# A change to a kernel

A Trainium2 kernel in Tile. Each change is traced through the code before it is run; then its result is given, and at the end why.

## The inputs

From the reference program:

~~~python
D_MODEL = 2048
BATCH = 1
SEQ = 256
DEPTH = 2
HEAD_DIM = 128
MIX_WIDTH = D_MODEL
GDN_HEADS = MIX_WIDTH // (2 * HEAD_DIM)
GDN_WIDTH = GDN_HEADS * HEAD_DIM
LRU_WIDTH = MIX_WIDTH - GDN_WIDTH
LRU_BLOCK = HEAD_DIM
LRU_BLOCKS = LRU_WIDTH // LRU_BLOCK
FOX_HEADS = MIX_WIDTH // (2 * HEAD_DIM)
FOX_WIDTH = FOX_HEADS * HEAD_DIM
MOBA_HEADS = (MIX_WIDTH - FOX_WIDTH) // HEAD_DIM
MOBA_WIDTH = MOBA_HEADS * HEAD_DIM
CONV_WIDTH = 4
GDN_CHUNK = 64
LRU_C = 8.0
FOX_Q_BLOCK = 128
MOBA_BLOCK = 256
MOBA_TOPK = 3
MOBA_Q_CHUNK = 16
ROPE_THETA = 500000.0
ROPE_DIM = HEAD_DIM // 4
D_FF = ((8 * D_MODEL + 3 * 256 - 1) // (3 * 256)) * 256
NORM_EPS = 1e-6
N_EVEN = (DEPTH + 1) // 2
N_ODD = DEPTH // 2
AB_SIZES = (GDN_WIDTH, GDN_WIDTH, GDN_WIDTH, GDN_WIDTH, GDN_HEADS, GDN_HEADS, LRU_WIDTH, LRU_WIDTH)
AB_IN = 4 * GDN_WIDTH + 2 * GDN_HEADS + 2 * LRU_WIDTH
CD_SIZES = (FOX_WIDTH, FOX_WIDTH, FOX_WIDTH, FOX_HEADS, MOBA_WIDTH, MOBA_WIDTH, MOBA_WIDTH)
~~~

The reference program's inputs, by name, type and shape:

~~~text
x: float32 [1, 256, 2048]
ab_norm: float32 [1, 2048]
ab_w_in: float32 [1, 2048, 6160]
ab_conv_qkv: float32 [1, 4, 3072]
ab_a_log: float32 [1, 8]
ab_dt_bias: float32 [1, 8]
ab_out_norm: float32 [1, 128]
ab_lru_conv_w: float32 [1, 4, 1024]
ab_lru_conv_b: float32 [1, 1024]
ab_lru_wa: float32 [1, 8, 128, 128]
ab_lru_ba: float32 [1, 1024]
ab_lru_wx: float32 [1, 8, 128, 128]
ab_lru_bx: float32 [1, 1024]
ab_lru_lambda: float32 [1, 1024]
ab_w_out: float32 [1, 2048, 2048]
cd_norm: float32 [1, 2048]
cd_w_in: float32 [1, 2048, 6152]
cd_f_bias: float32 [1, 8]
cd_w_out: float32 [1, 2048, 2048]
ffn_norm: float32 [2, 2048]
ffn_w_gate: float32 [2, 2048, 5632]
ffn_w_up: float32 [2, 2048, 5632]
ffn_w_down: float32 [2, 5632, 2048]
final_norm: float32 [2048]
~~~

## The kernel

This version passes the check below. Parts that the changes do not touch are left out, as marked.

~~~python
import concourse.bass as bass
from concourse import mybir
from concourse.mybir import dt
F32, F32R, I32 = dt.float32, dt.float32r, dt.int32
AF = mybir.ActivationFunctionType
ALU = mybir.AluOpType
AX = mybir.AxisListType
PSUM = bass.MemoryType.PSUM
D = 2048
T = 256
NK = D // 128
NH = 8
FF = 5632
NJ = FF // 128
NB = FF // 512
EPS = 1e-6
SCALE = 128 ** -0.5
_COLS = [("n0", 16), ("n1", 16), ("n2", 16), ("n3", 16), ("cq", 96), ("cl", 32), ("clb", 8),
         ("lba", 8), ("lbx", 8), ("lam", 8), ("on", 1), ("alog", 8), ("dtb", 8), ("fb", 8)]
COL, _o = {}, 0
for _n, _w in _COLS:
    COL[_n] = (_o, _o + _w)
    _o += _w
NCOL = _o
_TABS = [("ident", 128), ("e16", 16), ("e8", 8), ("ones", 128), ("vm", 128), ("u", 128), ("mz", 128), ("mneg", 128), ("mb", 128),
         ("ml", 32), ("i16", 16), ("half", 2)]
TAB, _o = {}, 0
for _n, _w in _TABS:
    TAB[_n] = (_o, _o + _w)
    _o += _w
NTAB = _o
NTAB0 = 280
HB = 8
class Phase:
    def tile(self, *a, **k):
        return self.pool.tile(*a, **k)
def body(tc, A, out):
    nc = tc.nc
    PE, S, V, G = nc.tensor, nc.scalar, nc.vector, nc.gpsimd
    from contextlib import ExitStack
    es = ExitStack()
    pool = lambda name, bufs, **kw: es.enter_context(tc.tile_pool(name=name, bufs=bufs, **kw))
    cst = pool("cst", 1)
    res = pool("res", 1)
    wr = pool("wr", 3)
    wh = pool("wh", 4)
    wl = pool("wl", 3)
    acc = pool("acc", 4, space=PSUM)
    msp = pool("msp", 4, space=PSUM)
    mx, ogp, fp = Phase(), Phase(), Phase()
    loads, more = [0], []
    def phase(mixer):
        st = ExitStack()
        sub = lambda name, bufs: st.enter_context(tc.tile_pool(name=name, bufs=bufs))
        ogp.pool = sub("og" if mixer else "hid", 3 if mixer else 1)
        if not mixer:
            fp.pool = sub("fp", 1)
        mx.pool = sub("mx" if mixer else "fx", 1)
        more[:] = [] if mixer else [1]
        loads[0] = -12
        return st
    def ms(shape, name):
        return msp.tile(shape, F32, tag="ms", name=name)
    h = res.tile([128, 2, D], F32, name="h")
    X = res.tile([128, NK, 2, T], F32R, name="X", tag="X")
    tab = cst.tile([128, NTAB], F32, name="tab")
    col = cst.tile([128, NCOL], F32, name="col")
    nc.scalar.dma_start(col[:, 0:16], A["col"][:, 0:16])
    wz = tab[:, 0:256]
    V.memset(wz, 0.0)
    S.activation(wz[:, 0:1], wz[:, 1:2], AF.Copy)
    Pz = ms([128, 256], "Pz")
    for _ in range(3):
        PE.matmul(Pz, wz[:, 128:256], wz[:, 0:256], start=True, stop=True)
    tb = {n: tab[:, a:b] for n, (a, b) in TAB.items()}
    cl = {n: col[:, a:b] for n, (a, b) in COL.items()}
    def rsqrt(y, x, tmp):
        V.tensor_scalar(out=tmp.bitcast(I32), in0=x.bitcast(I32), scalar1=1, scalar2=None, op0=ALU.logical_shift_right)
        V.tensor_scalar(out=y.bitcast(I32), in0=tmp.bitcast(I32), scalar1=-1, scalar2=0x5F3759DF,
                        op0=ALU.mult, op1=ALU.add)
        for _ in range(3):
            V.tensor_tensor(out=tmp, in0=y, in1=y, op=ALU.mult)
            V.scalar_tensor_tensor(out=tmp, in0=tmp, scalar=-0.5, in1=x, op0=ALU.mult, op1=ALU.mult)
            V.scalar_tensor_tensor(out=y, in0=tmp, scalar=1.5, in1=y, op0=ALU.add, op1=ALU.mult)
    def log1p_exp_negabs(y, x, n, name):
        u = mx.tile([128, n], F32, name=name + "_u", tag="sm", bufs=12)
        z = mx.tile([128, n], F32, name=name + "_z", tag="sm", bufs=12)
        z2 = mx.tile([128, n], F32, name=name + "_z2", tag="sm", bufs=12)
        V.scalar_tensor_tensor(out=u, in0=x, scalar=-1.0, in1=x, op0=ALU.mult, op1=ALU.min)
        S.activation(u, u, AF.Exp)
        yield
        V.tensor_scalar_add(z, u, 2.0)
        V.reciprocal(z, z)
        V.tensor_tensor(out=z, in0=z, in1=u, op=ALU.mult)
        V.tensor_tensor(out=z2, in0=z, in1=z, op=ALU.mult)
        V.tensor_scalar(out=y, in0=z2, scalar1=2.0 / 19, scalar2=2.0 / 17, op0=ALU.mult, op1=ALU.add)
        for c in (15, 13, 11, 9, 7, 5, 3, 1):
            V.tensor_tensor(out=y, in0=y, in1=z2, op=ALU.mult)
            V.tensor_scalar_add(y, y, 2.0 / c)
        V.tensor_tensor(out=y, in0=y, in1=z, op=ALU.mult)
    tasks, done, turns = [], set(), [1]
    count = [0]
    def start(gen, pace=2):
        if next(gen, tasks) is not tasks:
            tasks.append([count[0], gen, pace])
    def step(t):
        tasks.remove(t)
        if next(t[1], tasks) is not tasks:
            tasks.append([count[0], *t[1:]])
    def run(gen):
        while True:
            try:
                next(gen)
            except StopIteration as e:
                return e.value
    def need(what):
        while what not in done:
            step(tasks[0])
    def finish():
        while tasks:
            step(tasks[0])
    def tick():
        count[0] += 1
        n = 0
        odd = not more and count[0] % 2
        for t in list(tasks)[::turns[0]]:
            if count[0] - t[0] >= t[2] and n < (2 if more else 4) and not (odd and t[2] > 1):
                step(t)
                n += 1
    def load(src):
        loads[0] += 1
        if more and loads[0] > 0 and loads[0] % 7 in (1, 3, 5, 6):
            raw = mx.tile([128, 1024], F32, name="raw4", tag="raw4", bufs=4)
        else:
            raw = wr.tile([128, 1024], F32, name="raw")
        nc.sync.dma_start(raw, src)
        return raw
    def split(raw):
        hi = wh.tile([128, 1024], F32R, name="whi")
        lo = wl.tile([128, 1024], F32R, name="wlo")
        S.copy(hi, raw)
        V.tensor_sub(lo, raw, hi.bitcast(F32))
        return hi, lo
    def unit(src):
        return split(load(src))
    def wstat(src, wide=False, mid=None, spare=False):
        n = 2 if wide else 1
        P = ms([128, n, T], "Pw") if spare else acc.tile([128, n, T], F32, name="Pw", tag="acc")
        for u in range(2):
            hi, lo = (t.rearrange("p (k n) -> p k n", n=128) for t in unit(src[u]))
            for kk in range(8):
                k = 8 * u + kk
                if wide:
                    PE.matmul(P.rearrange("p a b -> p (a b)"), hi[:, kk], X[:, k].rearrange("p a b -> p (a b)"),
                              start=k == 0, stop=False)
                else:
                    PE.matmul(P[:, 0], hi[:, kk], X[:, k, 0], start=k == 0, stop=False)
                    PE.matmul(P[:, 0], hi[:, kk], X[:, k, 1], start=False, stop=False)
                PE.matmul(P[:, 0], lo[:, kk], X[:, k, 0], start=False, stop=k == NK - 1)
            if u == 1 and mid:
                mid()
            tick()
        return P if wide else P[:, 0]
    def first(src, n, w):
        xt = ogp.tile([128, NK, T], F32, name="xt", tag="og")
        rawb = ogp.tile([128, 4, 1024], F32, name="rawb", tag="og")
        raws = [h[:, u // 2, u % 2 * 1024:u % 2 * 1024 + 1024] for u in range(4)] + [rawb[:, u] for u in range(4)]
        Ps = [acc.tile([128, T], F32, name="Pw", tag="acc") for _ in range(n)]
        xload = lambda a, b: nc.sync.dma_start(xt[:, a:b], A["xt"][:, a:b])
        for u, raw in enumerate(raws):
            sv = src[:, 2 * u:2 * u + 2].rearrange("p k n -> p (k n)")
            if u == 0:
                for k in range(2):
                    xload(k, k + 1)
                    nc.sync.dma_start(raw[:, k * 512:k * 512 + 512], sv[:, k * 512:k * 512 + 512])
                continue
            xload(2 * u, 2 * u + 2)
            nc.sync.dma_start(raw, sv)
            if u == 5:
                nc.sync.dma_start(tab[:, 0:NTAB0], A["tab"][:, 0:NTAB0])
                nc.sync.dma_start(col[:, 16:], A["col"][:, 16:])
        for u, raw in enumerate(raws):
            hi = wh.tile([128, 1024], F32R, name="whi")
            lo = wl.tile([128, 1024], F32R, name="wlo")
            parts = [(0, 1), (1, 2)] if u == 0 else [(0, 2)]
            for a, b in parts:
                for k in range(2 * u + a, 2 * u + b):
                    S.activation(X[:, k, 0], xt[:, k], AF.Copy, scale=w[:, k:k + 1])
                    V.scalar_tensor_tensor(out=X[:, k, 1], in0=xt[:, k], scalar=w[:, k:k + 1], in1=X[:, k, 0].bitcast(F32),
                                           op0=ALU.mult, op1=ALU.subtract)
                c = slice(512 * a, 512 * b)
                S.copy(hi[:, c], raw[:, c])
                V.tensor_sub(lo[:, c], raw[:, c], hi[:, c].bitcast(F32))
                for k in range(2 * u + a, 2 * u + b):
                    for i, P in enumerate(Ps):
                        ws = slice((k % 2 * n + i) * 128, (k % 2 * n + i + 1) * 128)
                        PE.matmul(P, hi[:, ws], X[:, k, 0], start=k == 0, stop=False)
                        PE.matmul(P, hi[:, ws], X[:, k, 1], start=False, stop=False)
                        PE.matmul(P, lo[:, ws], X[:, k, 0], start=False, stop=k == NK - 1)
            if u % 2:
                tc.keep_in_program_order(S.activation(xt[:, 2 * u - 2:2 * u + 2], xt[:, 2 * u - 2:2 * u + 2], AF.Square))
        return Ps, xt
    def squares(sq):
        add = lambda a, b: V.tensor_tensor(out=sq[:, a], in0=sq[:, a], in1=sq[:, b], op=ALU.add)
        add(slice(0, 4), slice(4, 8))
        add(slice(8, 12), slice(12, 16))
        yield
        for a, n in ((8, 4), (2, 2), (1, 1)):
            add(slice(0, n), slice(a, a + n))
        yield
        P = ms([128, 2], "Prs")
        for t in range(2):
            PE.matmul(P[:, t:t + 1], sq[:, 0, t * 128:(t + 1) * 128], tb["ones"][:, 0:1], start=True, stop=True)
        rstd(P)
    def scaled(P, name, scale=1.0, tag="t1", bufs=5):
        a = mx.tile([128, T], F32, name=name, tag=tag, bufs=bufs)
        S.copy(a, P[:, 1])
        V.tensor_tensor(out=a, in0=P[:, 0], in1=a, op=ALU.add)
        if scale == 1.0:
            V.tensor_tensor(out=a, in0=a, in1=nrm["rb"], op=ALU.mult)
        else:
            V.scalar_tensor_tensor(out=a, in0=a, scalar=scale, in1=nrm["rb"], op0=ALU.mult, op1=ALU.mult)
        return a
    def xstat(xk, srcs, tail=0):
        Ps = [acc.tile([128, 512], F32, name=f"Px{t}", tag="acc") for t in range(2)]
        n = len(srcs) * 2
        held = []
        for u, src in enumerate(srcs):
            w = [t.rearrange("p (k n) -> p k n", n=512) for t in unit(src)]
            held.append((u, w))
            if u < len(srcs) - tail:
                todo, held = [(u, w, (0, 1))], []
            elif u < len(srcs) - 1:
                continue
            else:
                todo = [(*x, (t,)) for t in range(2) for x in held]
            for u1, (hi, lo), tt in todo:
                for kk in range(2):
                    k = 2 * u1 + kk
                    x = xk(k)
                    for t in tt:
                        ts = slice(t * 128, (t + 1) * 128)
                        PE.matmul(Ps[t], x[:, 0, ts], hi[:, kk], start=k == 0, stop=False)
                        PE.matmul(Ps[t], x[:, 0, ts], lo[:, kk], start=False, stop=False)
                        PE.matmul(Ps[t], x[:, 1, ts], hi[:, kk], start=False, stop=k == n - 1)
            tick()
        return Ps
    ssp = res.tile([128, 2, 4], F32, name="ssp")
    nrm = {}
    def sumsq(g, *ts):
        for t in ts or range(2):
            j = (mx.tile([128, 1024], F32, name="junk", tag="T", bufs=3)[:, 0:512] if more else
                 mx.tile([128, 512], F32, name="junk", tag="t2", bufs=4))
            S.activation(j, h[:, t, g * 512:(g + 1) * 512], AF.Square, accum_out=ssp[:, t, g:g + 1])
    def to_x(g, w, late=False):
        if late:
            yield
        for kt in range(4 * g, 4 * g + 4):
            P = ms([128, T], "Pt")
            for t in range(2):
                PE.transpose(P[:, t * 128:(t + 1) * 128], h[:, t, kt * 128:(kt + 1) * 128], tb["ident"])
            S.activation(X[:, kt, 0], P, AF.Copy, scale=w[:, kt:kt + 1])
            V.scalar_tensor_tensor(out=X[:, kt, 1], in0=P, scalar=w[:, kt:kt + 1], in1=X[:, kt, 0].bitcast(F32),
                                   op0=ALU.mult, op1=ALU.subtract)
    def rstd(P=None):
        x = mx.tile([128, 2], F32, name="rx", tag="sm", bufs=12)
        tmp = mx.tile([128, 2], F32, name="rt", tag="sm", bufs=12)
        rs = res.tile([128, 2], F32, name="rs", tag="rs", bufs=2)
        if P is None:
            V.tensor_reduce(out=x, in_=ssp, axis=AX.X, op=ALU.add)
            P = x
        V.tensor_scalar(out=x, in0=P, scalar1=1.0 / D, scalar2=EPS, op0=ALU.mult, op1=ALU.add)
        rsqrt(rs, x, tmp)
        nrm["rs"] = rs
    def rstd_rows():
        rs = nrm["rs"]
        dg = mx.tile([128, 2, 128], F32, name="dg", tag="t1", bufs=5)
        P = ms([128, 2, 128], "Prb")
        for t in range(2):
            V.tensor_scalar_mul(dg[:, t], tb["ident"], rs[:, t:t + 1])
            PE.matmul(P[:, t], tb["ones"], dg[:, t], start=True, stop=True)
        rb = res.tile([128, T], F32, name="rb", tag="rb", bufs=1)
        S.copy(rb, P.rearrange("p a b -> p (a b)"))
        nrm["rb"] = rb
    def out_proj(xk, srcs4, then=None, tail=0):
        for g in range(4):
            Ps = xstat(xk, srcs4(g), tail if g == 3 else 0)
            for t in range(2):
                hs = h[:, t, g * 512:(g + 1) * 512]
                V.tensor_tensor(out=hs, in0=Ps[t], in1=hs, op=ALU.add)
            if then:
                then(g)
    def norm_then(w):
        def f(g):
            sumsq(g)
            start(to_x(g, w, late=True))
            if g == 3:
                finish()
        return f
    def total(a, b, name):
        t = mx.tile([128, 1024], F32, name=name, tag="T", bufs=3)
        V.tensor_tensor(out=t, in0=a, in1=b, op=ALU.add)
        hi = fp.tile([128, 1024], F32R, name="thi", tag="thi", bufs=2)
        lo = fp.tile([128, 1024], F32R, name="tlo", tag="tlo", bufs=2)
        S.copy(hi, t)
        V.tensor_sub(lo, t, hi.bitcast(F32))
        return t, (hi, lo)
    def combine(x4):
        f = mx.tile([128, 4, T], F32, name="cf", tag="T", bufs=3)
        c = mx.tile([128, 4, 2, 128], F32, name="cc4", tag="T", bufs=3)
        r = fp.tile([128, 2, 4, 2, 128], F32R, name="comb", tag="comb", bufs=3)
        V.tensor_tensor(out=f, in0=x4[:, :, 0].bitcast(F32), in1=x4[:, :, 1].bitcast(F32), op=ALU.add)
        a11, a21, a12, a22 = (f[:, 2 * j:2 * j + 2, t * 128:(t + 1) * 128] for j in range(2) for t in range(2))
        for i, (x, y) in enumerate(((a21, a22), (a21, a11), (a22, c[:, 1]), (a12, c[:, 2]))):
            V.tensor_tensor(out=c[:, i], in0=x, in1=y, op=ALU.subtract)
        S.copy(r[:, 0], c)
        V.tensor_tensor(out=r[:, 1], in0=c, in1=r[:, 0].bitcast(F32), op=ALU.subtract)
        return r
    class Bank:
        def __init__(self, t, n):
            self.t, self.n, self.i = t, n, 0
        def add(self, A, B):
            hi, lo = (t.rearrange("p (k n) -> p k n", n=512) for t in B)
            for kk in range(2):
                xh, xl = A(kk)
                PE.matmul(self.t, xh, hi[:, kk], start=self.i == kk == 0, stop=False)
                PE.matmul(self.t, xh, lo[:, kk], start=False, stop=False)
                PE.matmul(self.t, xl, hi[:, kk], start=False, stop=kk == 1 and self.i == self.n - 1)
            self.i += 1
    def block(src, x, comb, nd, hooks, tail=0, lead=2):
        plain = [(i, u) for m in range(nd) if m not in comb for u in (2 * m, 2 * m + 1) for i in range(2)]
        n, ns = len(plain) // 2, len(comb)
        F = [[Bank(acc.tile([128, 512], F32, name=f"F{t}{i}", tag="acc"), n + (ns if t * i == 0 else 0)) for i in range(2)]
             for t in range(2)]
        M = [Bank(ms([128, 512], f"M{j}"), ns) for j in range(4)] if ns else []
        def xs(k, t):
            return [x(k)[:, j, t * 128:(t + 1) * 128] for j in range(2)]
        def seven(m):
            c = comb[m]()
            cx = lambda i: lambda kk: [c[:, j, i, kk] for j in range(2)]
            q = lambda j, t: lambda kk: xs(4 * m + 2 * j + kk, t)
            b11 = load(src(0, 2 * m))
            M[0].add(q(0, 0), split(b11))
            yield
            b12 = load(src(1, 2 * m))
            t, w = total(b11, b12, "T1")
            M[1].add(cx(0), w)
            yield
            b22 = load(src(1, 2 * m + 1))
            F[0][1].add(cx(3), split(b22))
            yield
            M[3].add(cx(1), total(b12, b22, "T3")[1])
            yield
            t, w = total(t, b22, "T2")
            M[2].add(cx(2), w)
            yield
            b21 = load(src(0, 2 * m + 1))
            F[0][0].add(q(1, 0), split(b21))
            yield
            F[1][0].add(q(1, 1), total(t, b21, "T4")[1])
            yield
        def ends():
            c1, v, w5, w7 = (mx.tile([128, 512], F32, name=f"e{i}", tag=f"e{i}", bufs=1) for i in range(4))
            S.copy(c1, M[0].t)
            for o, a, b, op in ((v, M[2], c1, ALU.subtract), (w5, M[1], v, ALU.add), (v, M[3], v, ALU.add), (w7, M[3], w5, ALU.add)):
                V.tensor_tensor(out=o, in0=a.t, in1=b, op=op)
            return [[c1, w5], [v, w7]]
        sevens = [s for m in comb for s in [seven(m)] for _ in range(7)]
        trail = 3 if ns == 1 and nd > 3 else 2
        gaps = max(len(plain) - lead - trail, 1)
        held, e, k = [], None, 0
        for j, (i, u) in enumerate(plain):
            if j in hooks:
                hooks[j]()
            w = unit(src(i, u))
            held.append((i, u, w))
            if j < len(plain) - tail:
                todo, held = [(*held[0], (0, 1))], []
            elif j < len(plain) - 1:
                continue
            else:
                todo = [(*y, (t,)) for t in range(2) for y in held]
            for i1, u1, w1, tt in todo:
                for t in tt:
                    F[t][i1].add(lambda kk: xs(2 * u1 + kk, t), w1)
            tick()
            while k < len(sevens) and k < (j - lead + 2) * len(sevens) // gaps:
                next(sevens[k])
                k += 1
                if k == len(sevens):
                    e = ends()
        return [[y.t for y in f] for f in F], e
    def ffn(L, then, fin=None):
        gu, dn = A[f"gu{L}"], A[f"dn{L}"]
        todo, cx, ch = [], {}, {}
        def turn():
            Ps = []
            for hid, j, t, a in todo:
                P = ms([128, 4, 128], "Ph")
                for i in range(4):
                    PE.transpose(P[:, i], a[:, i * 128:(i + 1) * 128], tb["ident"])
                Ps.append((P, hid[:, 4 * j:4 * j + 4, :, t * 128:(t + 1) * 128]))
            todo.clear()
            for P, d in Ps:
                S.copy(d[:, :, 0], P)
                V.tensor_tensor(out=d[:, :, 1], in0=P, in1=d[:, :, 0].bitcast(F32), op=ALU.subtract)
        b = 0
        for groups in ((0, 2, 2, 2), (2, 2, 2, 2), (2, 2, 2)):
            piece = len(groups)
            hid = ogp.tile([128, 16, 2, T], F32R, name="hid", tag="hid")
            late = {4: lambda hid=hid: ch.update({0: combine(hid[:, 0:4])})}
            for j in range(piece):
                hooks = {2: turn} if todo else {}
                if b == 0:
                    hooks[5] = lambda: cx.update({0: combine(X[:, 0:4])})
                    hooks[8] = rstd
                    hooks[10] = lambda: cx.update({1: combine(X[:, 4:8])})
                if j == 1 and piece == 3:
                    hooks.update(late)
                F, e = block(lambda i, u: gu[b, u, i], lambda k: X[:, k], {m: lambda m=m: cx[m] for m in range(groups[j])}, 4, hooks)
                a = [fp.tile([128, 512], F32, name=f"fa{t}", tag="fa", bufs=2) for t in range(2)]
                for t in range(2):
                    if e:
                        V.tensor_tensor(out=a[t], in0=F[t][0], in1=e[t][0], op=(ALU.add, ALU.subtract)[t])
                    S.activation(a[t], a[t] if e else F[t][0], AF.Silu, scale=nrm["rs"][:, t:t + 1])
                for t in range(2):
                    if e:
                        V.tensor_tensor(out=e[t][1], in0=F[t][1], in1=e[t][1], op=ALU.add)
                    V.scalar_tensor_tensor(out=a[t], in0=e[t][1] if e else F[t][1], scalar=nrm["rs"][:, t:t + 1], in1=a[t],
                                           op0=ALU.mult, op1=ALU.mult)
                    todo.append((hid, j, t, a[t]))
                b += 1
            u0 = 2 * (b - piece)
            for p in range(2):
                end = b == NB and p == 1
                hooks = {2: turn} if todo else {}
                if p == 0 and piece == 4:
                    hooks.update(late)
                F, e = block(lambda i, u: dn[2 * p + i, u0 + u], lambda k: hid[:, k], {0: lambda: ch[0]}, piece, hooks,
                             3 if end and fin else 0, 5 if 4 in hooks else 2)
                hs = [[h[:, t, (2 * p + i) * 512:(2 * p + i + 1) * 512] for i in range(2)] for t in range(2)]
                for t in range(2):
                    for i in range(2):
                        V.tensor_tensor(out=e[t][i], in0=hs[t][i], in1=e[t][i], op=ALU.subtract if t > i else ALU.add)
                for t in range(2):
                    for i in range(2):
                        V.tensor_tensor(out=hs[t][i], in0=F[t][i], in1=e[t][i], op=ALU.add)
                    if end and fin:
                        fin(t)
                if b == NB and not (end and fin):
                    then(2 * p)
                    then(2 * p + 1)
    def small_proj(src, n):
        raw = mx.tile([128, NK, n], F32, name="sraw", tag="t1", bufs=5)
        nc.sync.dma_start(raw, src)
        yield
        w = mx.tile([128, NK, 2, n], F32R, name="sw2", tag="t2", bufs=4)
        S.copy(w[:, :, 0], raw)
        V.tensor_sub(w[:, :, 1], raw, w[:, :, 0].bitcast(F32))
        yield
        P = ms([2 * n, 2 * T], "Ps")
        for k in range(NK):
            PE.matmul(P, w[:, k].rearrange("p a b -> p (a b)"), X[:, k].rearrange("p a b -> p (a b)"),
                      start=k == 0, stop=k == NK - 1)
        sp = mx.tile([2 * n, 2, T], F32, name="sp", tag="t2", bufs=4)
        S.copy(sp.rearrange("p a b -> p (a b)"), P)
        yield
        Q = ms([128, 2, n], "Psq")
        e = tb[f"e{n}"][0:2 * n]
        for t in range(2):
            for i in range(2):
                PE.matmul(Q[:, t], sp[:, i, t * 128:(t + 1) * 128], e, start=i == 0, stop=i == 1)
        o = mx.tile([128, 2, n], F32, name="so", tag="so", bufs=1)
        for t in range(2):
            V.tensor_scalar_mul(o[:, t], Q[:, t], nrm["rs"][:, t:t + 1])
        return o
    def conv(P, w, bias=None):
        x = mx.tile([128, T], F32, name="cx", tag="cx", bufs=2)
        if len(P.shape) == 3:
            S.copy(x, P[:, 1])
            V.tensor_tensor(out=x, in0=P[:, 0], in1=x, op=ALU.add)
            P = x
        V.tensor_tensor(out=x, in0=P, in1=nrm["rb"], op=ALU.mult)
        c = mx.tile([128, T], F32, name="cv", tag="cv", bufs=4)
        if bias is None:
            S.activation(c, x, AF.Copy, scale=w[:, 3:4])
        else:
            S.activation(c, x, AF.Identity, scale=w[:, 3:4], bias=bias)
        for i in range(1, 4):
            V.scalar_tensor_tensor(out=c[:, i:], in0=x[:, 0:T - i], scalar=w[:, 3 - i:4 - i], in1=c[:, i:],
                                   op0=ALU.mult, op1=ALU.add)
        return c
    def mixer0():
        W = A["w0w"]
        beta = mx.tile([128, 2, NH], F32, name="beta")
        gg = mx.tile([128, 2, NH], F32, name="gg")
        eG = mx.tile([128, 2, 2, NH], F32, name="eG")
        neG = mx.tile([128, NH], F32, name="neG")
        def gates():
            ba = yield from small_proj(A["w0s"], 16)
            S.activation(beta, ba[:, :, 0:NH], AF.Sigmoid)
            ea = mx.tile([128, NH], F32, name="ea")
            S.activation(ea, cl["alog"], AF.Exp)
            xa = mx.tile([128, 2, NH], F32, name="xa", tag="sm", bufs=12)
            for t in range(2):
                V.tensor_tensor(out=xa[:, t], in0=ba[:, t, NH:], in1=cl["dtb"], op=ALU.add)
            xaf, ggf = (t.rearrange("p a b -> p (a b)") for t in (xa, gg))
            yield from log1p_exp_negabs(ggf, xaf, 16, "sp")
            V.scalar_tensor_tensor(out=ggf, in0=xaf, scalar=0.0, in1=ggf, op0=ALU.max, op1=ALU.add)
            for t in range(2):
                V.scalar_tensor_tensor(out=gg[:, t], in0=gg[:, t], scalar=-1.0, in1=ea, op0=ALU.mult, op1=ALU.mult)
            for _ in range(3):
                yield
            Pc = ms([128, 2, 16], "Pcum")
            PE.matmul(Pc[:, 0], tb["u"], ggf, start=True, stop=True)
            PE.matmul(Pc[:, 1], tb["vm"], ggf, start=True, stop=True)
            S.activation(eG.rearrange("p a b c -> p a (b c)"), Pc, AF.Exp)
            V.tensor_scalar_mul(neG, eG[:, 0, 1], -1.0)
            done.add("gates")
        c8 = mx.tile([128, 8], F32, name="c8")
        def lru_rate():
            nl = mx.tile([128, 16], F32, name="nl", tag="nl", bufs=1)[:, 0:8]
            V.tensor_scalar_mul(nl, cl["lam"], -1.0)
            yield from log1p_exp_negabs(c8, nl, 8, "sl")
            V.scalar_tensor_tensor(out=c8, in0=nl, scalar=0.0, in1=c8, op0=ALU.max, op1=ALU.add)
            V.tensor_scalar_mul(c8, c8, 8.0)
            done.add("rate")
        lsc = []
        HS = mx.tile([128, 8, T], F32, name="HS", tag="hs", bufs=1)
        def lru_tile(n, P, lw):
            R, XI = lsc[0][:, 0], lsc[0][:, 1]
            xc = conv(P, cl["cl"][:, 4 * n:4 * n + 4], cl["clb"][:, n:n + 1])
            yield
            Pg = ms([128, 2, T], "Pgate")
            PE.matmul(Pg[:, 0], lw[:, 0], xc, start=True, stop=True)
            PE.matmul(Pg[:, 1], lw[:, 1], xc, start=True, stop=True)
            S.activation(R[:, n], Pg[:, 0], AF.Sigmoid, bias=cl["lba"][:, n:n + 1])
            S.activation(XI[:, n], Pg[:, 1], AF.Sigmoid, bias=cl["lbx"][:, n:n + 1])
            S.activation(R[:, n], R[:, n], AF.Copy, scale=c8[:, n:n + 1])
            V.tensor_tensor(out=XI[:, n], in0=XI[:, n], in1=xc, op=ALU.mult)
            done.add(f"lru{n}")
        def lru_scan():
# ... lines 543 to 545 left out
            R, XI = lsc[0][:, 0], lsc[0][:, 1]
            halves = [(slice(None), slice(None), slice(a, a + 128)) for a in (0, 128)]
            for b in halves:
                S.activation(HS[b], R[b], AF.Tanh)
                yield
            for b in halves:
                S.activation(R[b], R[b], AF.Exp, scale=-1.0)
                yield
            for n in range(0, 10, 2):
                if n < 8:
                    a2 = mx.tile([128, 2, T], F32, name="a2", tag="t2", bufs=4)
# ... lines 557 to 560 left out
                yield
            for b in halves:
                S.activation(HS[b], HS[b], AF.Sqrt)
                yield
# ... lines 565 to 574 left out
        def head_conv(hd, i, P, dst):
            c = conv(P, cl["cq"][:, 4 * (8 * i + hd):4 * (8 * i + hd) + 4])
            if dst is None:
                S.activation(c, c, AF.Silu)
                return c
            for ch in range(2):
                S.activation(dst[ch], c[:, ch * 128:(ch + 1) * 128], AF.Silu)
        def pair_task(pr):
# ... lines 583 to 586 left out
            x, tmp, r = (mx.tile([128, 2, 2, 2], F32, name=f"ss{i}", tag="sm", bufs=12) for i in range(3))
            decs = []
            for j, hd in enumerate(hds):
                qk = qks[hd]
                sq = mx.tile([128, 2, 2, 128], F32, name="sq", tag="t2", bufs=4)
                vg = mx.tile([128, 2, 128], F32, name="vg", tag="t1", bufs=5)
# ... lines 593 to 603 left out
                dec = mx.tile([128, 2, 128], F32, name="dec", tag="t1", bufs=5)
# ... lines 605 to 609 left out
            if h0 == 0:
                cols[gr] = mx.tile([128, 4, 2, 4], F32, name="cc", tag="cc", bufs=2)
# ... lines 612 to 617 left out
            for hh, (hd, dec) in enumerate(zip(hds, decs), h0):
# ... lines 619 to 622 left out
                vt = mx.tile([128, 2, 128], F32, name="vt", tag="vt", bufs=HB)
                kt = mx.tile([128, 128], F32, name="kt", tag="kt", bufs=HB)
# ... lines 625 to 632 left out
                if hh == 0:
                    mats[gr] = ogp.tile([128, 4, 8, 128], F32, name="gsc", tag="og")
# ... lines 635 to 647 left out
        def group_task(gr):
# ... lines 649 to 653 left out
            Xi = mx.tile([128, 8, 32], F32, name="Xi", tag="xi", bufs=1)
            Vc = mx.tile([128, 8, 32], F32, name="Vc", tag="t1", bufs=5)
            L = mx.tile([128, 8, 16], F32, name="L16", tag="l16", bufs=3)
            Xs = mx.tile([128, 8, 16], F32, name="X16", tag="l16", bufs=3)
            tmp = mx.tile([128, 8, 16], F32, name="tmp16", tag="l16", bufs=3)
            def to_px():
                for q in range(4):
                    s = slice(32 * q, 32 * q + 32)
                    V.transpose(out=Px[s, :, s], in_=Xi[s])
# ... lines 663 to 669 left out
            for l in range(1, 15):
# ... lines 671 to 674 left out
                V.tensor_tensor(out=Xs[:, :, 0:n], in0=Xs[:, :, 0:n], in1=tmp[:, :, 0:n], op=ALU.subtract)
                if l % 2 == 0 and l < 14:
                    yield
            for i in range(2):
# ... lines 679 to 687 left out
            V1 = mx.tile([128, 8, 32], F32, name="V1", tag="t1", bufs=5)
# ... lines 689 to 698 left out
            V1 = mx.tile([128, 8, 32], F32, name="V3", tag="t1", bufs=5)
# ... lines 700 to 710 left out
            for a, b in pairs:
                V.tensor_scalar_mul(Px[a, :, b], P2[a], -1.0)
            Sst, outs = None, []
            cc = cols[gr]
            for ch in range(2):
                z = [heads[hd][1][:, ch] for hd in hds]
                yield
                if ch == 1:
                    zt = mx.tile([128, 4, 128], F32, name="zv", tag="t2", bufs=4)
# ... lines 720 to 730 left out
                y = mx.tile([128, 4, 128], F32, name="y", tag="t2", bufs=4)
# ... lines 732 to 734 left out
                c1 = mx.tile([128, 4, 128], F32, name="c1", tag="t2", bufs=4)
# ... lines 736 to 744 left out
                if ch == 0:
                    PS = ms([128, 4, 128], "PS")
                    for hh, hd in enumerate(hds):
                        PE.matmul(PS[:, hh], heads[hd][2], y[:, hh], start=True, stop=True)
                    Sst = mx.tile([128, 4, 128], F32, name="Sst", tag="Sst", bufs=1)
# ... lines 750 to 753 left out
                o = mx.tile([128, 4, 128], F32, name="orw", tag="orw", bufs=2)
# ... lines 755 to 766 left out
            so = mx.tile([128, 2, 4], F32, name="sso", tag="sm", bufs=12)
            for ch, o in enumerate(outs):
                for hh in range(4):
                    j = mx.tile([128, 128], F32, name="junk2", tag="t2", bufs=4)
                    S.activation(j, o[:, hh], AF.Square, accum_out=so[:, ch, hh:hh + 1])
            yield
            r2 = mx.tile([128, 2, 4], F32, name="rq4b", tag="sm", bufs=12)
            r3 = mx.tile([128, 2, 4], F32, name="rq4c", tag="sm", bufs=12)
# ... lines 775 to 784 left out
            if gr == 0:
                mats["O"] = ogp.tile([128, 8, 2, T], F32R, name="Od", tag="og")
            yield
            for ch, o in enumerate(outs):
                PT = ms([128, 4, 128], "PT")
# ... lines 790 to 793 left out
                V.scalar_tensor_tensor(out=d[:, :, 1], in0=PT, scalar=cl["on"][:, 0:1], in1=d[:, :, 0].bitcast(F32),
                                       op0=ALU.mult, op1=ALU.subtract)
            done.add(f"group{gr}")
        def zproj(zg):
            Ps = xstat(lambda k: X[:, k], [A["w0x"][zg, u] for u in range(8)])
            if zg == 1:
                need("group0")
            zsil = mx.tile([128, 2, 512], F32, name="zsil", tag="zs", bufs=1)
            for t in range(2):
                S.activation(zsil[:, t], Ps[t], AF.Silu, scale=nrm["rs"][:, t:t + 1])
            zs[zg] = zsil
        waiting, qks, vals = [], {}, {}
        def convs(n):
            for hd, which, P in [waiting.pop(0) for _ in waiting[:n]]:
                if hd not in qks:
                    qks[hd] = [mx.tile([128, 2, 128], F32, name=f"qk{ch}", tag=f"qk{ch}", bufs=(4, HB)[ch]) for ch in range(2)]
                c = head_conv(hd, (1, 0, 2)[which], P, [q[:, which] for q in qks[hd]] if which < 2 else None)
                if which == 2:
                    vals[hd] = c
                elif which == hd % 2 == 1:
                    start(pair_task(hd // 2))
        def ready():
            rstd_rows()
            start(gates())
# ... lines 818 to 822 left out
        for n, o in enumerate(order[4:]):
            waiting.append((*o, wstat(tile_of(*o), True, mid=ready if n == 1 else None, spare=n < 3)))
            if n == 0:
                nc.sync.dma_start(tab[:, NTAB0:], A["tab"][:, NTAB0:])
                start(lru_rate())
                continue
            if n >= 8 and n < 12:
                nc.sync.dma_start(h[:, :, (n - 8) * 512:(n - 7) * 512], A["x"][:, :, (n - 8) * 512:(n - 7) * 512])
            convs(2)
            if o == (NH - 1, 2):
                convs(8)
            if o[1] == 2 and o[0] % 4 == 3:
                start(group_task(o[0] // 4))
        lsc.append(ogp.tile([128, 2, 8, T], F32, name="lsc", tag="og"))
        for n in range(8):
            lw = mx.tile([128, 2, 128], F32, name="lw", tag="t1", bufs=5)
# ... lines 839 to 843 left out
        Ol = ogp.tile([128, 8, 2, T], F32R, name="Ol", tag="og")
# ... lines 845 to 856 left out
    def mixer1():
        W = A["w1w"]
        lf = mx.tile([128, 2, NH], F32, name="lf")
        lw = mx.tile([128, 2, 40], F32, name="lfw")
        nf = mx.tile([40, 3, 128], F32R, name="nf", tag="Sst", bufs=1)
        def forget():
            ff = yield from small_proj(A["w1s"], 8)
            xf = mx.tile([128, 2, NH], F32, name="xf", tag="nl", bufs=1)
# ... lines 865 to 882 left out
        rope = mx.tile([32, 2, T], F32, name="rope", tag="zs", bufs=1)
        nc.sync.dma_start(rope, A["rope"])
        vv = ogp.tile([128, 2, 2, 1024], F32, name="vv", tag="og")
        Of = ogp.tile([128, 8, 2, T], F32R, name="Of", tag="og")
        Om = ogp.tile([128, 8, 2, T], F32R, name="Om", tag="og")
        def values(i):
            for g in range(2):
                Ps = xstat(lambda k: X[:, k], [A["w1x"][2 * i + g, u] for u in range(8)])
                if i == g == 0:
                    rstd()
                    start(forget(), 1)
                for t in range(2):
                    V.tensor_scalar_mul(vv[:, i, t, g * 512:(g + 1) * 512], Ps[t], nrm["rs"][:, t:t + 1])
        def attend(i, hd, q, k, O):
            if i == 0:
                sel = mx.tile([40, 128], F32R, name="sel", tag="kt", bufs=HB)
# ... lines 899 to 904 left out
            for dst, qs, ks in ((sc[:, 0], slice(0, 128), slice(0, 128)), (wide, slice(128, 256), slice(0, 256))):
                PE.matmul(dst, q[:, qs], k[:, ks], start=i == 1, stop=i == 1 or dst is wide)
            p = mx.tile([128, 3, 128], F32, name="pr", tag="t2", bufs=4)
            m = mx.tile([128, 2], F32, name="mxx", tag="sm", bufs=12)
            s = mx.tile([128, 2], F32, name="sxx", tag="sm", bufs=12)
# ... lines 910 to 921 left out
            PT = ms([128, 3, 128], "PpT")
            for b in range(3):
                PE.transpose(PT[:, b], p[:, b], tb["ident"])
            pt = mx.tile([128, 3, 128], F32, name="pt", tag="t2", bufs=4)
# ... lines 926 to 934 left out
        def qk_head(i, hd):
            r = []
            for which in range(2):
                t = scaled(wstat(W[16 * i + 2 * hd + which], True), "qkt", SCALE if which == 0 else 1.0, "vt", HB)
                if i == 1:
                    sw = mx.tile([32, T], F32, name="sw", tag="t1", bufs=5)
                    V.stream_shuffle(sw, t[0:32], rot)
                    V.tensor_tensor(out=sw, in0=sw, in1=rope[:, 1], op=ALU.mult)
                    V.tensor_tensor(out=t[0:32], in0=t[0:32], in1=rope[:, 0], op=ALU.mult)
                    V.tensor_tensor(out=t[0:32], in0=t[0:32], in1=sw, op=ALU.add)
                r.append(t)
            return r
        turns[0] = -1
        for i, O in ((0, Of), (1, Om)):
# ... lines 949 to 968 left out
    def first_half(g):
        if g == 0:
            fo.append(res.tile([128, 3, D], F32, name="fin", tag="X"))
            nc.sync.dma_start(fo[0][:, 2], A["fw"].to_broadcast([128, D]))
        sumsq(g)
        for t in range(2):
            V.tensor_tensor(out=fo[0][:, t, cs[g]], in0=h[:, t, cs[g]], in1=fo[0][:, 2, cs[g]], op=ALU.mult)
        if g == 1:
            V.tensor_reduce(out=part, in_=ssp[:, :, 0:2], axis=AX.X, op=ALU.add)
            V.tensor_scalar(out=part, in0=part, scalar1=1.0 / D, scalar2=EPS, op0=ALU.mult, op1=ALU.add)
            S.activation(pre, part, AF.Sqrt)
# ... lines 980 to 985 left out
        V.scalar_tensor_tensor(out=z, in0=ssp[:, t, 2:3], scalar=1.0 / D, in1=part[:, t:t + 1], op0=ALU.mult, op1=ALU.add)
        V.scalar_tensor_tensor(out=x, in0=ssp[:, t, 3:4], scalar=1.0 / D, in1=z, op0=ALU.mult, op1=ALU.add)
        S.activation(y, x, AF.Sqrt)
        V.reciprocal(y, y)
        V.tensor_tensor(out=z, in0=y, in1=y, op=ALU.mult)
        V.scalar_tensor_tensor(out=z, in0=z, scalar=-0.5, in1=x, op0=ALU.mult, op1=ALU.mult)
        V.scalar_tensor_tensor(out=y, in0=z, scalar=1.5, in1=y, op0=ALU.add, op1=ALU.mult)
# ... lines 993 to 998 left out
    part, pre, xf, yf, zf = (res.tile([128, 2], F32, name=f"fin{i}") for i in range(5))
# ... lines 1000 to 1002 left out
def layout(inputs):
    import numpy as np
    I = {k: np.asarray(v) for k, v in inputs.items()}
    f = np.float32
    ca = np.ascontiguousarray
    def wtiles(w, cols):
        return ca(np.stack([w[:, c:c + 128].reshape(-1, 128, 128).reshape(2, 8, 128, 128).transpose(0, 2, 1, 3).reshape(2, 128, -1)
                            for c in cols]))
    def xgroups(w, cols):
        return ca(np.stack([w[:, c:c + 512].reshape(-1, 2, 128, 512).transpose(0, 2, 1, 3).reshape(-1, 128, 1024)
                            for c in cols]))
    r = {}
# ... lines 1015 to 1051 left out
    j32 = np.arange(32)
    ml = (i[:, None] // 16 % 2 == j32[None] // 16) & (j32[None] % 16 < i[:, None] % 16)
    half = 16
    inv = 500000.0 ** (-np.arange(half) / half)
    ang = np.arange(T)[None, :] * inv.astype(f)[:, None].astype(np.float64)
    cos, sin = np.cos(ang), np.sin(ang)
    r["rope"] = ca(np.stack([np.concatenate([cos, cos]), np.concatenate([-sin, sin])], 1).astype(f))
    t = dict(ident=np.eye(128), ones=np.ones((128, 128)), vm=i[:, None] > i[None], u=i[:, None] <= i[None],
             mz=np.zeros((128, 128)), mneg=np.where(i[None] <= i[:, None], 0.0, -1e30),
             mb=(b16[:, None] + 1 == b16[None]) & (b16[:, None] % 2 == 0),
             ml=ml, i16=i[:, None] % 16 == np.arange(16)[None], half=b16[:, None] % 2 == np.arange(2)[None],
             e16=i[:, None] % 16 == np.arange(16)[None], e8=i[:, None] % 8 == np.arange(8)[None],
             )
    r["tab"] = ca(np.concatenate([np.asarray(t[n], f) for n, _ in _TABS], 1))
    return r
def kernel(**inputs):
    import numpy as np
# ... lines 1069 to 1073 left out
    A = {n: nc.dram_tensor(f"in_{n}", a.shape, dt.from_np(a.dtype), kind="ExternalInput").ap() for n, a in arrays.items()}
    out = nc.dram_tensor("out_h", (128, 2, D), F32, kind="ExternalOutput").ap()
    with _tile.TileContext(nc) as tc:
        body(tc, A, out)
    r = _run(nc, [{f"in_{n}": a for n, a in arrays.items()}], core_ids=[0])
    return np.ascontiguousarray(r.results[0]["out_h"].transpose(1, 0, 2).reshape(1, T, D))
~~~

## The check

Each version is built for the chip and then run in the instruction-level simulator with its race detector on. The run must end, and the outputs must be finite and agree with the reference within bounds. A version can fail by a data race, a semaphore race, a deadlock, NaN or inf, wrong values, a read of memory that it has not written, or a refusal by the build. The simulator fills memory that was never written with NaN and refuses most reads of bytes that still belong to an earlier tile. Tile gives a tile its slot at its first write; tiles of one tag take their slots in the order in which the code first writes them, while other ready work may be reordered; a deadlock over slots is found when the kernel is built.

## Change 1, to the kernel above

~~~diff
--- before.py
+++ after.py
@@ -129,8 +129,8 @@
                 n += 1
     def load(src):
         loads[0] += 1
-        if more and loads[0] > 0 and loads[0] % 7 in (1, 3, 5, 6):
-            raw = mx.tile([128, 1024], F32, name="raw4", tag="raw4", bufs=4)
+        if more and loads[0] > 0 and loads[0] % 8 in (1, 3, 4, 6, 7):
+            raw = mx.tile([128, 1024], F32, name="raw4", tag="raw4", bufs=5)
         else:
             raw = wr.tile([128, 1024], F32, name="raw")
         nc.sync.dma_start(raw, src)
@@ -249,7 +249,7 @@
     nrm = {}
     def sumsq(g, *ts):
         for t in ts or range(2):
-            j = (mx.tile([128, 1024], F32, name="junk", tag="T", bufs=3)[:, 0:512] if more else
+            j = (fp.tile([128, 512], F32, name="junk", tag="fa", bufs=2) if more else
                  mx.tile([128, 512], F32, name="junk", tag="t2", bufs=4))
             S.activation(j, h[:, t, g * 512:(g + 1) * 512], AF.Square, accum_out=ssp[:, t, g:g + 1])
     def to_x(g, w, late=False):
@@ -297,17 +297,20 @@
             if g == 3:
                 finish()
         return f
-    def total(a, b, name):
-        t = mx.tile([128, 1024], F32, name=name, tag="T", bufs=3)
-        V.tensor_tensor(out=t, in0=a, in1=b, op=ALU.add)
+    def halves(t):
         hi = fp.tile([128, 1024], F32R, name="thi", tag="thi", bufs=2)
         lo = fp.tile([128, 1024], F32R, name="tlo", tag="tlo", bufs=2)
         S.copy(hi, t)
         V.tensor_sub(lo, t, hi.bitcast(F32))
-        return t, (hi, lo)
+        return hi, lo
+    def total(a, b, t=None):
+        if t is None:
+            t = mx.tile([128, 1024], F32, name="T", tag="T", bufs=2)
+        V.tensor_tensor(out=t, in0=a, in1=b, op=ALU.add)
+        return t, halves(t)
     def combine(x4):
-        f = mx.tile([128, 4, T], F32, name="cf", tag="T", bufs=3)
-        c = mx.tile([128, 4, 2, 128], F32, name="cc4", tag="T", bufs=3)
+        f = mx.tile([128, 4, T], F32, name="cf", tag="T", bufs=2)
+        c = mx.tile([128, 4, 2, 128], F32, name="cc4", tag="T", bufs=2)
         r = fp.tile([128, 2, 4, 2, 128], F32R, name="comb", tag="comb", bufs=3)
         V.tensor_tensor(out=f, in0=x4[:, :, 0].bitcast(F32), in1=x4[:, :, 1].bitcast(F32), op=ALU.add)
         a11, a21, a12, a22 = (f[:, 2 * j:2 * j + 2, t * 128:(t + 1) * 128] for j in range(2) for t in range(2))
@@ -343,21 +346,22 @@
             M[0].add(q(0, 0), split(b11))
             yield
             b12 = load(src(1, 2 * m))
-            t, w = total(b11, b12, "T1")
+            t, w = total(b11, b12)
+            G.dma_start(b12, src(1, 2 * m + 1), accum_op=ALU.add)
             M[1].add(cx(0), w)
             yield
             b22 = load(src(1, 2 * m + 1))
             F[0][1].add(cx(3), split(b22))
             yield
-            M[3].add(cx(1), total(b12, b22, "T3")[1])
-            yield
-            t, w = total(t, b22, "T2")
+            t, w = total(t, b22, t)
             M[2].add(cx(2), w)
             yield
             b21 = load(src(0, 2 * m + 1))
             F[0][0].add(q(1, 0), split(b21))
             yield
-            F[1][0].add(q(1, 1), total(t, b21, "T4")[1])
+            F[1][0].add(q(1, 1), total(t, b21, t)[1])
+            yield
+            M[3].add(cx(1), halves(b12))
             yield
         def ends():
             c1, v, w5, w7 = (mx.tile([128, 512], F32, name=f"e{i}", tag=f"e{i}", bufs=1) for i in range(4))
@@ -416,7 +420,7 @@
                     hooks[8] = rstd
                     hooks[10] = lambda: cx.update({1: combine(X[:, 4:8])})
                 if j == 1 and piece == 3:
-                    hooks.update(late)
+                    hooks[6] = late[4]
                 F, e = block(lambda i, u: gu[b, u, i], lambda k: X[:, k], {m: lambda m=m: cx[m] for m in range(groups[j])}, 4, hooks)
                 a = [fp.tile([128, 512], F32, name=f"fa{t}", tag="fa", bufs=2) for t in range(2)]
                 for t in range(2):
~~~

### Trace

1. The hunks in order.
 - `load`: modulus 7 to 8, with residues (1, 3, 4, 6, 7); tag raw4 goes from 4 to 5 slots of 4 KiB.
 - `sumsq`: the junk tile moves from mx tag T to fp tag fa, [128,512].
 - `halves` is split out of `total`; `total` takes an optional t to overwrite; tag T drops to 2 slots, for `combine` too.
 - `seven`: T3 is replaced by a GpSimd accumulating DMA into b12; T2 and T4 are formed in place in t; the M[3] product moves last.
 - `ffn`: in the three-block piece the hidden-state combine moves from hook 4 to hook 6.

2. Space. raw4 grows by 1024·4 = 4096 bytes per partition. T shrinks by one slot of the same 4096 bytes (cf is 4·256·4 and cc4 is 4·2·128·4, both 4096). Both tags are in the mx pool. The fa tag keeps its 2048-byte slots, since [128,512] F32 is what `fa{t}` already has. The sum is unchanged.

3. Junk in fa. Could a live fa tile block it? The a[t] tiles sit in `todo` until `turn`. `if b == NB and not (end and fin)` calls `then` after a down block, and that block ran `hooks = {2: turn}` if anything was pending, so `todo` is empty and both fa slots can be released. Each junk ends with its activation. With `more` set, `phase` has opened `fp.pool`; with `more` empty, the t2 branch is taken. The call inside second_half is left out.

4. Algebra of `seven`. `total(b11, b12)` gives t = b11+b12. The DMA adds `src(1, 2 * m + 1)`, which is b22, to b12, so b12 becomes b12+b22, the former T3. `total(t, b22, t)` gives b11+b12+b22, the former T2; `total(t, b21, t)` gives the former T4. Pairing is kept: M[3] with cx(1), M[2] with cx(2), F[1][0] with q(1,1). Values agree up to the same fp32 additions.

5. Accumulating DMA. Is it legal? The Trainium skill's DMA page ties accumulation during DMA to SWDGE, issued from GpSimd; `G.dma_start` is that. Source and b12 are both F32 [128,1024], so nothing is cast, and no destination element is named twice.
 The same page warns that nothing holds the bytes between the accumulate's read and write, so order with other accesses matters. The sync load writes b12; the V add reads b12 after that load completes; the accumulate writes b12, so Tile's WAW and WAR tracking makes it wait for both. Next comes `halves(b12)`, whose S.copy and V.tensor_sub read after the DMA's write. No other access of b12 lies between.

6. In-place t. `V.tensor_tensor(out=t, in0=a, in1=b)` with a = t reads and writes the same elements. The VectorE page gives tensor_tensor no two-port mode, so no split-half hazard arises. Readers of the previous value, the S.copy and V.tensor_sub in `halves`, precede the overwrite in code and are tracked as WAR.

7. Step and bank counts. `sevens` repeats each generator 7 times. New yields: after M[0], M[1], F[0][1], M[2], F[0][0], F[1][0], M[3]: seven. Each M bank still gets one add per seven, as `Bank(ms(...), ns)` expects; the three F banks with t·i = 0 still get one extra each. `ends()` runs only at `k == len(sevens)`, after M[3]'s stop.

8. Deadlock on T with two slots. t now lives from step 2 to step 6 of a seven, and `combine` needs two slots at once (cf read while cc4 is written). A combine inside a live seven would make a third T tile live in code order.
 - b = 0: groups[0] is 0, so hooks 5 and 10 meet no seven.
 - Piece 3, j = 1: groups is 2, so plain has 8 entries, 14 steps, gaps = 8−2−2 = 4. The bound is j·14//4: 0, 3, 7, 10, 14 for j = 0 to 4. Hook 4 would have come at k = 10, with the second t live. Hook 6 comes after k = 14, with no t live, and 6 is within 0 to 7.
 - Piece 4, down p = 0: hook 4, lead 5, plain 12, trail 3, gaps 4; the bound is (j−3)·7//4, so the first step runs after unit 4, behind the hook.
 All three close: at most two T tiles are live in code order.

9. Is ch[0] still ready after the move to hook 6? hid[:, 0:4] is written by `turn` at hook 2 of that same j = 1 block, and ch[0] is first fetched in the later down block. The comb tag holds cx[0], cx[1] and ch: three slots, with the earlier ch finished in the prior down blocks.

10. Raw slots. b12 now lives from step 2 to step 7. Worst case, all loads in wr (3 slots): between steps 3 and 4 b12 and b22 are live, and one plain raw comes in and dies in `split`: three. Between steps 5 and 6 it is b12, b21 and a plain raw: three. At step 2 it is b11 and b12. Sevens run in sequence, so two b12 never coexist. raw4 has five slots, so any division by the modulus fits. A load thus never needs a release from later code; slots come from a free pool.

11. PSUM slots. M banks take ms slots at first write. In gu blocks `turn` at hook 2 meets k = 3: M[0] and M[1] live plus two Ph, four of four. M[3] is claimed later than before, so nothing in ms tightens; Pt from `to_x` waits at most for `ends`, which needs no further ms slot. thi/tlo are consumed by the add following each `halves`.

12. Names. `halves` inside lru_scan is a local list and does not replace the body-level function. All three `total` calls match the new signature. Whether left-out body lines rebind the name is not shown.

13. Forecast: no fault follows from the printed lines. The riskiest new access is the accumulate into b12; the tracked write after `total(b11, b12)` and before `halves(b12)` closes it. The riskiest slot use, combine beside t, is closed by `hooks[6] = late[4]`. A pass is expected, with the residue on the builder's handling of the SWDGE accumulate.

Verdict before the run: it passes the check (chance of passing: 84 in 100).

### Result

The version passed the check. It also gave the right result on a Trainium2 chip.

## Why change 1 passed

A near version deadlocked:

~~~text
DeadlockException: Deadlock detected!
Tile fin_19497 (needed by I-19498, InstDMACopy from kernel.py::975) is waiting for a slot of tag 'X' of pool 'res' (bufs=1); all of that tag's slots are held by X_77.
Tile cc4_9358 (needed by I-9361, InstTensorTensor from kernel.py::317) is waiting for a slot of tag 'T' of pool 'fx' (bufs=2); all of that tag's slots are held by T1_9332, cf_9357.
Tile raw_9722 (needed by I-9723, InstDMACopy from kernel.py::136) is waiting for a slot of tag 'raw' (without tag= or offset=, a tile's tag is its name) of pool 'wr' (bufs=3); all of that tag's slots are held by raw_9560, raw_9601, raw_9683.
[cut]
~~~

From that version to this one:

~~~diff
--- before.py
+++ after.py
@@ -250,5 +250,5 @@
     def sumsq(g, *ts):
         for t in ts or range(2):
-            j = (mx.tile([128, 1024], F32, name="junk", tag="T", bufs=2)[:, 0:512] if more else
+            j = (fp.tile([128, 512], F32, name="junk", tag="fa", bufs=2) if more else
                  mx.tile([128, 512], F32, name="junk", tag="t2", bufs=4))
             S.activation(j, h[:, t, g * 512:(g + 1) * 512], AF.Square, accum_out=ssp[:, t, g:g + 1])
@@ -304,6 +304,7 @@
         V.tensor_sub(lo, t, hi.bitcast(F32))
         return hi, lo
-    def total(a, b, name):
-        t = mx.tile([128, 1024], F32, name=name, tag="T", bufs=2)
+    def total(a, b, t=None):
+        if t is None:
+            t = mx.tile([128, 1024], F32, name="T", tag="T", bufs=2)
         V.tensor_tensor(out=t, in0=a, in1=b, op=ALU.add)
         return t, halves(t)
@@ -346,5 +347,5 @@
             yield
             b12 = load(src(1, 2 * m))
-            t, w = total(b11, b12, "T1")
+            t, w = total(b11, b12)
             G.dma_start(b12, src(1, 2 * m + 1), accum_op=ALU.add)
             M[1].add(cx(0), w)
@@ -353,5 +354,5 @@
             F[0][1].add(cx(3), split(b22))
             yield
-            t, w = total(t, b22, "T2")
+            t, w = total(t, b22, t)
             M[2].add(cx(2), w)
             yield
@@ -359,5 +360,5 @@
             F[0][0].add(q(1, 0), split(b21))
             yield
-            F[1][0].add(q(1, 1), total(t, b21, "T4")[1])
+            F[1][0].add(q(1, 1), total(t, b21, t)[1])
             yield
             M[3].add(cx(1), halves(b12))
@@ -420,5 +421,5 @@
                     hooks[10] = lambda: cx.update({1: combine(X[:, 4:8])})
                 if j == 1 and piece == 3:
-                    hooks.update(late)
+                    hooks[6] = late[4]
                 F, e = block(lambda i, u: gu[b, u, i], lambda k: X[:, k], {m: lambda m=m: cx[m] for m in range(groups[j])}, 4, hooks)
                 a = [fp.tile([128, 512], F32, name=f"fa{t}", tag="fa", bufs=2) for t in range(2)]
~~~

The tightest place is tag "T", cut to `bufs=2`. `combine` needs both slots at once: `cf` is read while `cc4` is written. Any tile of `seven` still live there is a third.

In the three-block piece at `j == 1`, `groups[j]` is 2, so 8 plain entries drive 14 steps with `gaps` 4. After entries 0 to 4, `k` is 0, 3, 7, 10, 14. `hooks[6] = late[4]` runs `combine` after all 14. The near version's `hooks.update(late)` ran it at entry 4, with `k` at 10: the second `seven` had done three steps and its T1 was live.

The message shows this: `cc4` waits while "T1_9332, cf_9357" hold both slots. T1's last read was `total(t, b22, "T2")`, which first writes T2 in the same tag, after `cc4`; by the given rule that tiles of one tag are first written in code order, the cycle closes. The waits on `X` and `raw` are likely consequences.

This version also removes the T2 and T4 tiles through `total(t, b22, t)` and `total(t, b21, t)`, so finishing a `seven` claims no further T slot. The third difference moves the junk tile of `sumsq` from tag "T" to "fa"; no junk tile is among the holders printed. Whether any one of these edits alone would suffice was not run.

In the four-block piece `combine` stays at entry 4, but `5 if 4 in hooks else 2` delays the first step until after that entry.

The trace in hindsight. Step 8 decided it. Its counts (0, 3, 7, 10, 14) recount correctly, and its remark that hook 4 "would have come at k = 10, with the second t live" is the near version's deadlock. Step 8 argued by live tiles and did not separate the hook's move from the in-place sums, which also remove two claims on the tag. The result settles step 13's doubt about the builder's handling of the accumulating DMA into `b12`, and the chip run gave the right result too. On step 12's open point, the pass shows that no left-out line rebinds `halves` in a way that breaks its uses. Step 3 left the `sumsq` call in second_half open; the pass shows no fault there.

To carry over. When a tag loses a slot, run the interleaving counter to each hook that claims tiles of that tag, and check whether the holder's release needs a later first write in the same tag.
